# Down projection: the weight-side sums of the summed (seven-product) blocks move from the vector engine to GpSimd, with the stage-ring waits adjusted

A Trainium2 kernel in raw Bass, reviewed for correctness before it was run.

## The reference

~~~python
import jax, jax.numpy as jnp
from jax import lax
import numpy as np
D_MODEL = 2048
BATCH = 1
SEQ = 256
DEPTH = 1
HEAD_DIM = 128
MIX_WIDTH = D_MODEL
N_HEADS = MIX_WIDTH // HEAD_DIM
N_HEADS_MOBA = N_HEADS // 2
N_HEADS_DIL = N_HEADS - N_HEADS_MOBA
W_MOBA = N_HEADS_MOBA * HEAD_DIM
W_DIL = N_HEADS_DIL * HEAD_DIM
QKV_SPLITS = (W_MOBA, 2 * W_MOBA, 3 * W_MOBA, 3 * W_MOBA + W_DIL, 3 * W_MOBA + 2 * W_DIL)
ROT_DIM = HEAD_DIM // 4
ROPE_THETA = 500000.0
MOBA_BLOCK = 256
MOBA_TOPK = 3
MOBA_QCHUNK = 32
DIL_PAIRS = ((128, 1), (512, 4), (2048, 16))
DIL_BLOCK = 128
D_FF = 4 * D_MODEL
CONV_WIDTH = 3
RMS_EPS = 1e-6
SCALE = HEAD_DIM ** -0.5
NEG = -1e30
kernel_name = 'hymba_moba_dilated_convffn_block'
def rms_norm(x, g):
    xf = x.astype(jnp.float32)
    y = xf * lax.rsqrt(jnp.mean(xf * xf, axis=-1, keepdims=True) + RMS_EPS)
    return (y * g.astype(jnp.float32)).astype(x.dtype)
def partial_rope(t, positions):
    half = ROT_DIM // 2
    inv_freq = ROPE_THETA ** (-jnp.arange(half, dtype=jnp.float32) / half)
    ang = positions.astype(jnp.float32)[..., None] * inv_freq
    cos = jnp.cos(ang)[:, :, None, :]
    sin = jnp.sin(ang)[:, :, None, :]
    tr = t[..., :ROT_DIM].astype(jnp.float32)
    t1, t2 = tr[..., :half], tr[..., half:]
    rot = jnp.concatenate([t1 * cos - t2 * sin, t2 * cos + t1 * sin], axis=-1).astype(t.dtype)
    return jnp.concatenate([rot, t[..., ROT_DIM:]], axis=-1)
def moba_attention(q, k, v):
    B, S, H, Dh = q.shape
    nb = -(-S // MOBA_BLOCK)
    Sp = nb * MOBA_BLOCK
    k_top = min(MOBA_TOPK, nb - 1)
    pad = ((0, 0), (0, Sp - S), (0, 0), (0, 0))
    kbh = jnp.pad(k, pad).reshape(B, nb, MOBA_BLOCK, H, Dh).transpose(0, 3, 1, 2, 4)
    vbh = jnp.pad(v, pad).reshape(B, nb, MOBA_BLOCK, H, Dh).transpose(0, 3, 1, 2, 4)
    q_pos = jnp.arange(S, dtype=jnp.int32)
    q_blk = q_pos // MOBA_BLOCK
    qh = q.transpose(0, 2, 1, 3)
    own = jnp.broadcast_to(q_blk[None, None, :, None], (B, H, S, 1))
    own_valid = jnp.ones((B, H, S, 1), dtype=bool)
    if k_top > 0:
        k_mean = jnp.mean(kbh.astype(jnp.float32), axis=3)
        gate = jnp.einsum('bhsd,bhnd->bhsn', qh.astype(jnp.float32), k_mean)
        fully_past = jnp.arange(nb)[None, :] < q_blk[:, None]
        gate = jnp.where(fully_past, gate, NEG)
        _, top_idx = lax.top_k(gate, k_top)
        top_idx = top_idx.astype(jnp.int32)
        sel = jnp.concatenate([top_idx, own], axis=-1)
        valid = jnp.concatenate([top_idx < q_blk[:, None], own_valid], axis=-1)
    else:
        sel, valid = own, own_valid
    nsel = sel.shape[-1]
    C = MOBA_QCHUNK
    NC = S // C
    def to_chunks(t):
        return jnp.moveaxis(t.reshape((B, H, NC, C) + t.shape[3:]), 2, 0)
    bi = jnp.arange(B)[:, None, None, None]
    hi = jnp.arange(H)[None, :, None, None]
    def chunk(args):
        qc, selc, validc, posc = args
        kg = kbh[bi, hi, selc]
        vg = vbh[bi, hi, selc]
        s = jnp.einsum('bhcd,bhcjkd->bhcjk', qc, kg, preferred_element_type=jnp.float32) * SCALE
        key_pos = selc[..., None] * MOBA_BLOCK + jnp.arange(MOBA_BLOCK, dtype=jnp.int32)
        mask = validc[..., None] & (key_pos <= posc[None, None, :, None, None])
        s = jnp.where(mask, s, NEG).reshape(B, H, C, nsel * MOBA_BLOCK)
        p = jax.nn.softmax(s, axis=-1).reshape(B, H, C, nsel, MOBA_BLOCK)
        return jnp.einsum('bhcjk,bhcjkd->bhcd', p.astype(vg.dtype), vg,
                          preferred_element_type=jnp.float32)
    out = lax.map(chunk, (to_chunks(qh), to_chunks(sel), to_chunks(valid), q_pos.reshape(NC, C)))
    return jnp.moveaxis(out, 0, 2).reshape(B, H, S, Dh).transpose(0, 2, 1, 3)
def dilated_branch(q, k, v, window, dilation):
    B, S, H, Dh = q.shape
    n_back = window // dilation
    unit = dilation * DIL_BLOCK
    Sp = -(-S // unit) * unit
    L = Sp // dilation
    nblk = L // DIL_BLOCK
    def split(t):
        t = jnp.pad(t, ((0, 0), (0, Sp - S), (0, 0), (0, 0))).reshape(B, L, dilation, H, Dh)
        return t.transpose(0, 2, 3, 1, 4).reshape(B, dilation, H, nblk, DIL_BLOCK, Dh)
    def with_prev(t):
        prev = jnp.pad(t, ((0, 0), (0, 0), (0, 0), (1, 0), (0, 0), (0, 0)))[:, :, :, :-1]
        return jnp.concatenate([prev, t], axis=4)
    qs = split(q)
    kk = with_prev(split(k))
    vv = with_prev(split(v))
    s = jnp.einsum('brhnqd,brhnkd->brhnqk', qs, kk, preferred_element_type=jnp.float32) * SCALE
    qi = jnp.arange(DIL_BLOCK) + DIL_BLOCK
    ki = jnp.arange(2 * DIL_BLOCK)
    dist = qi[:, None] - ki[None, :]
    band = (dist >= 0) & (dist <= n_back)
    blk_ok = (jnp.arange(nblk)[:, None, None] > 0) | (ki[None, None, :] >= DIL_BLOCK)
    mask = band[None] & blk_ok
    s = jnp.where(mask, s, NEG)
    m = jnp.max(s, axis=-1, keepdims=True)
    p = jnp.exp(s - m)
    den = jnp.sum(p, axis=-1, keepdims=True)
    o = jnp.einsum('brhnqk,brhnkd->brhnqd', p.astype(vv.dtype), vv,
                   preferred_element_type=jnp.float32) / den
    lse = (m + jnp.log(den))[..., 0]
    o = o.reshape(B, dilation, H, L, Dh).transpose(0, 3, 1, 2, 4).reshape(B, Sp, H, Dh)[:, :S]
    lse = lse.reshape(B, dilation, H, L).transpose(0, 3, 1, 2).reshape(B, Sp, H)[:, :S]
    return o, lse
def dilated_mixture(q, k, v):
    outs, lses = [], []
    for window, dilation in DIL_PAIRS:
        o, lse = dilated_branch(q, k, v, window, dilation)
        outs.append(o)
        lses.append(lse)
    w = jax.nn.softmax(jnp.stack(lses, axis=0), axis=0)
    return jnp.sum(w[..., None] * jnp.stack(outs, axis=0), axis=0)
def conv_glu_ffn(h, w_gate, w_up, conv_w, conv_b, w_down):
    S = h.shape[1]
    g = h @ w_gate
    u = h @ w_up
    gp = jnp.pad(g, ((0, 0), (CONV_WIDTH - 1, 0), (0, 0)))
    g = conv_b + gp[:, 0:S] * conv_w[0]
    for j in range(1, CONV_WIDTH):
        g = g + gp[:, j:j + S] * conv_w[j]
    return (jax.nn.gelu(g, approximate=True) * u) @ w_down
def setup_inputs(seed: int = 0) -> dict:
    key = jax.random.key(seed)
    ks = jax.random.split(key, 14)
    f32 = jnp.float32
    def nrm(k, shape, scale):
        return jax.random.normal(k, shape, f32) * scale
    def gain(k, n):
        return 1.0 + 0.02 * jax.random.normal(k, (DEPTH, n), f32)
    return {
        'x': jax.random.normal(ks[0], (BATCH, SEQ, D_MODEL), f32),
        'positions': jnp.broadcast_to(jnp.arange(SEQ, dtype=jnp.int32), (BATCH, SEQ)),
        'attn_pre_g': gain(ks[1], D_MODEL),
        'w_qkv': nrm(ks[2], (DEPTH, D_MODEL, 3 * MIX_WIDTH), D_MODEL ** -0.5),
        'moba_out_g': gain(ks[3], W_MOBA),
        'dil_out_g': gain(ks[4], W_DIL),
        'w_o': nrm(ks[5], (DEPTH, MIX_WIDTH, D_MODEL), MIX_WIDTH ** -0.5),
        'attn_post_g': gain(ks[6], D_MODEL),
        'ffn_pre_g': gain(ks[7], D_MODEL),
        'w_gate': nrm(ks[8], (DEPTH, D_MODEL, D_FF), D_MODEL ** -0.5),
        'w_up': nrm(ks[9], (DEPTH, D_MODEL, D_FF), D_MODEL ** -0.5),
        'conv_w': nrm(ks[10], (DEPTH, CONV_WIDTH, D_FF), CONV_WIDTH ** -0.5),
        'conv_b': nrm(ks[11], (DEPTH, D_FF), 0.01),
        'w_down': nrm(ks[12], (DEPTH, D_FF, D_MODEL), D_FF ** -0.5),
        'ffn_post_g': gain(ks[13], D_MODEL),
    }
def reference(x, positions, attn_pre_g, w_qkv, moba_out_g, dil_out_g, w_o, attn_post_g,
              ffn_pre_g, w_gate, w_up, conv_w, conv_b, w_down, ffn_post_g):
    B, S, _ = x.shape
    for l in range(DEPTH):
        h = rms_norm(x, attn_pre_g[l])
        qkv = h @ w_qkv[l]
        qa, ka, va, qb, kb, vb = jnp.split(qkv, QKV_SPLITS, axis=-1)
        qa = partial_rope(qa.reshape(B, S, N_HEADS_MOBA, HEAD_DIM), positions)
        ka = partial_rope(ka.reshape(B, S, N_HEADS_MOBA, HEAD_DIM), positions)
        va = va.reshape(B, S, N_HEADS_MOBA, HEAD_DIM)
        qb = partial_rope(qb.reshape(B, S, N_HEADS_DIL, HEAD_DIM), positions)
        kb = partial_rope(kb.reshape(B, S, N_HEADS_DIL, HEAD_DIM), positions)
        vb = vb.reshape(B, S, N_HEADS_DIL, HEAD_DIM)
        oa = moba_attention(qa, ka, va).astype(x.dtype).reshape(B, S, W_MOBA)
        ob = dilated_mixture(qb, kb, vb).astype(x.dtype).reshape(B, S, W_DIL)
        mix = jnp.concatenate([rms_norm(oa, moba_out_g[l]), rms_norm(ob, dil_out_g[l])], axis=-1)
        x = x + rms_norm(mix @ w_o[l], attn_post_g[l])
        h = rms_norm(x, ffn_pre_g[l])
        y = conv_glu_ffn(h, w_gate[l], w_up[l], conv_w[l], conv_b[l], w_down[l])
        x = x + rms_norm(y, ffn_post_g[l])
    return x
_drawn_inputs = setup_inputs
def setup_inputs(seed=0):
    import zlib
    import numpy as np
    out = dict(_drawn_inputs(seed))
    spreads = {}
    factors = {'moba_out_g': 17.632,
     'dil_out_g': 16.813,
     'attn_post_g': 3.406,
     'ffn_pre_g': 3.417,
     'conv_b': 24.02,
     'ffn_post_g': 16.659}
    for name, (base, spread) in spreads.items():
        noise = np.random.default_rng([zlib.crc32(name.encode()), seed]).standard_normal(out[name].shape)
        drawn = base * np.exp(spread * noise) if base else spread * noise
        out[name] = __import__('jax').numpy.asarray(drawn.astype(out[name].dtype))
    for name, factor in factors.items():
        out[name] = (out[name] * factor).astype(out[name].dtype)
    return out
~~~

## The kernel before

This version passed the check below.

Parts that the change does not touch are left out, as marked.

~~~python
from contextlib import ExitStack
import concourse.bass as bass
from concourse import mybir
ALU = mybir.AluOpType
ACT = mybir.ActivationFunctionType
AX_X = mybir.AxisListType.X
F32 = mybir.dt.float32
F32R = mybir.dt.float32r
I32 = mybir.dt.int32
P = 128
SEQ = 256
D = 2048
DFF = 4 * D
DH = 128
HEADS = D // DH
GROUP_HEADS = HEADS // 2
GROUP_W = GROUP_HEADS * DH
TT = SEQ // P
KT = D // P
FT = DFF // P
CHUNK = 512
CT = CHUNK // P
QUADS = HEADS // CT
CHUNKS_PER_GROUP = GROUP_W // CHUNK
UNIT = 1024
RING = 4
CHUNK_UNITS = KT // 2
QUAD_UNITS = 3 * CHUNK_UNITS
OUT_CHUNKS = D // CHUNK
O_START = QUADS * QUAD_UNITS
O_UNITS = OUT_CHUNKS * CHUNK_UNITS
F_START = O_START + O_UNITS
F_ITERS = DFF // CHUNK
F_UNITS = 2 * CHUNK_UNITS
D_START = F_START + F_ITERS * F_UNITS
PASSES = 2
PAIRS = FT // 2
SUMMED = ((5, 9, 13, 17, 21, 25, 29), (4, 8, 12, 16, 20, 24, 27))
SLOTS = 6
A_SLOTS = 8
KEYS = 3 * P
SCALE = float(DH) ** -0.5
EPS = 1e-6
ROT = DH // 4
NEG = -1e30
TWO_PI_PARTS = (6.28125, 2029 / 2.0 ** 20, 3.019915981956753e-07)
ROUND_MAGIC = 12582912.0
PI = 3.1415925
# ... lines 49 to 68 left out
def layer_kernel(nc, x, positions, attn_pre_g, w_qkv, moba_dil_g, w_o, attn_post_g, ffn_pre_g,
                 w_gate, w_up, conv, w_down, ffn_post_g, identity, score_mask, key_count,
                 rope_cols, out):
    with ExitStack() as ctx:
        def sb(name, shape, dt=F32):
            return ctx.enter_context(nc.sbuf_tensor(name, shape, dt))
        def sem(name):
            return ctx.enter_context(nc.semaphore(name))
# ... lines 77 to 110 left out
        KIB = 1024
        ARENA = 80 * KIB
# ... lines 113 to 131 left out
        V = place("V", [P, TT, CHUNK])
# ... lines 133 to 174 left out
        X_PARTS = ((0, 256), (256, 512), (512, 1024), (1024, 1536), (1536, 2048))
        OPENING, WARM_UP = 3, 8
        table_warm = sb("table_warm", [P, 1])
        psum = ctx.enter_context(nc.psum_tensor("psum", [P, 8 * CHUNK], F32))
        bank = [psum[:, b * CHUNK:(b + 1) * CHUNK] for b in range(8)]
        Q_BANK, V_BANK, WARM_BANK, S_BANK, O_BANK = 0, 2, 5, 6, 7
        PAIR = 2 * P
        PAIR_UNITS = CHUNK_UNITS // 2
        PAIR_PHASES = ((0, 0), (1, 0), (0, 1), (1, 1))
        PAIR_BANKS = ((0, 1), (2, 3), (4, 5), (0, 1))
        FIRST_K_BANKS = ((4, 5), (6, 7))
        QK_ROW_BANK = (0, 4)
        HEAD_ORDER = tuple((part, 2 * pair + h) for pair in range(2) for part in range(2) for h in range(2))
        HEAD_PLACE = {head: place for place, head in enumerate(HEAD_ORDER)}
        FIRST_HEAD_AT = (12, 13, 16, 17, 18, 19, 20, 21)
        HEAD_AT = (10, 11, 14, 15, 18, 19, 20, 21)
        GATE_BANK, UP_BANK, ENTRY_BANKS = 0, 2, (2, 3, 6, 7)
        QUADRANT = 32
        SSQ_COL = KEYS
# ... lines 194 to 283 left out
        HALF = CHUNK_UNITS // 2
# ... lines 285 to 287 left out
        ATTEND_AT = (0, 4, 8, 12)
        ATTEND_TAIL = (-4, -1, 1, 3)
        GROUP_AT = 9
        LAST_CHUNK_AT = (OUT_CHUNKS - 1) * HALF
        GROUP_B_AT = OUT_CHUNKS * HALF
# ... lines 293 to 312 left out
        FRONT = 4
        T_BLOCKS = (P // QUADRANT) ** 2
# ... lines 315 to 317 left out
        WIDE_FROM = SUMMED[0][0]
        slot_of, slot_free, first_slot, last_slot, entry, entry_block = [], [], [], [], [], []
        in_turn = [(s, D_START - RING + s + 1) for s in range(RING)]
        for g, (p, q) in enumerate(blocks):
            summed = q in SUMMED[p]
            if g == WIDE_FROM:
                in_turn = [(s, 0) for s in range(RING, SLOTS)] + in_turn
            first_slot.append(len(slot_of))
            for v in range(first_slot[g], first_slot[g] + (4 if summed else 2)):
                s, free = in_turn.pop(0)
                slot_of.append(s)
                slot_free.append(free)
                in_turn.append((s, D_START + v + 1))
            last_slot.append(len(slot_of) - 1)
            entry.append(len(entry_block))
            entry_block += [g, g] if summed else [g]
        ENDS = tuple(PAIRS * p + SUMMED[p][-1] for p in range(PASSES))
        FINAL = PASSES * PAIRS - 2
        def slot_used(v):
            return D_START + v + 1
        def block_used(g):
            return slot_used(last_slot[g])
        def unit_taken(u):
            return D_START + u + 1 if u < 0 else D_START + first_slot[u // 2] + u % 2 + 1
        def sums_before(g):
            return sum(q in SUMMED[p] for p, q in blocks[:g])
        def c_bank(p, t, c):
            return bank[4 * (1 - p) + 2 * t + c]
# ... lines 346 to 356 left out
        def _(sp):
            def load(rnd, s, src, parts):
                wait_from(sp, s_lo, 4 * rnd + s - 3)
                dst = stage[s][:, :].rearrange("p (a n) -> p a n", a=parts)
                sp.dma_start(dst, src).then_inc(s_stage[s], 16)
            def load_x(q):
                cs = slice(*X_PARTS[q])
                sp.dma_start(resid[:, :, cs], x_rows[:, :, cs]).then_inc(s_x[q], 16)
            def load_half(n, kk):
                sp.dma_start(stage[n][:, kk * CHUNK:(kk + 1) * CHUNK],
                             qkv_rows[:, 2 * n + kk, 0:CHUNK]).then_inc((s_open_w[n], s_stage[n])[kk], 16)
            def load_quad(i):
                def at(part):
# ... lines 370 to 391 left out
                        kp = n % CHUNK_UNITS
                        load(rnd, s, qkv_rows[:, 2 * kp:2 * kp + 2, bass.ds(at(2), CHUNK)], 2)
            def load_constants():
                sp.dma_start(cols[:, KT:2 * KT], ffn_pre_g).then_inc(s_const, 16)
                sp.dma_start(cols[:, 2 * KT:3 * KT], moba_dil_g).then_inc(s_const, 16)
                sp.dma_start(conv_c[:, :, :], conv).then_inc(s_const, 16)
                sp.dma_start(mask_t[:, :, :], score_mask.rearrange("g p k -> p g k")).then_inc(s_const, 16)
                sp.dma_start(count_t[:, :, :], key_count.rearrange("g p k -> p g k")).then_inc(s_const, 16)
            sp.dma_start(ident[:, :], identity).then_inc(s_ident, 16)
            load_x(0)
            load_quad(0)
            load_constants()
            with sp.Fori(1, QUADS - 1) as i:
                load_quad(i)
            sp.dma_start(post_g[:, :], attn_post_g.to_broadcast((P, D))).then_inc(s_post_g, 16)
            load_quad(QUADS - 1)
            for m, (c, kp) in enumerate(o_units):
                load((O_START + m) // RING, m % RING,
                     o_rows[:, 2 * kp:2 * kp + 2, c * CHUNK:(c + 1) * CHUNK], 2)
            def load_ffn(i):
                for n in range(F_UNITS):
                    rows = gate_rows if n < CHUNK_UNITS else up_rows
                    kp = n % CHUNK_UNITS
                    load(i * (F_UNITS // RING) + F_START // RING + n // RING, n % RING,
                         rows[:, 2 * kp:2 * kp + 2, bass.ds(i * CHUNK, CHUNK)], 2)
            load_ffn(0)
            sp.dma_start(ffn_g[:, :], ffn_post_g.to_broadcast((P, D))).then_inc(s_ffn_g, 16)
            with sp.Fori(1, F_ITERS) as i:
                load_ffn(i)
            for g, (p, q) in enumerate(blocks):
                for j in range(2):
                    u = 2 * g + j
                    sp.wait_ge(s_lo, unit_taken(u - RING))
                    sp.dma_start(stage[u % RING][:, :], down_rows[:, 2 * q + j, p * UNIT:(p + 1) * UNIT]
                                 ).then_inc(s_stage[u % RING], 16)
            for t in range(TT):
                for c in (0, 2):
                    sp.wait_ge(s_res, t * OUT_CHUNKS + c + 1)
                    sp.dma_start(out_rows[:, t, c * CHUNK:(c + 1) * CHUNK],
                                 y_of(c // 2, t, c % 2)).then_inc(s_store, 16)
            sp.wait_ge(s_store, 16 * OUT_CHUNKS * TT)
        @block.scalar
        def _(act):
            act.dma_start(cols[:, 0:KT], attn_pre_g).then_inc(s_cols, 16)
            act.dma_start(pos_i[:, :], positions.to_broadcast((ROT, SEQ))).then_inc(s_rope_in, 16)
            act.dma_start(rope_c[:, :], rope_cols).then_inc(s_rope_in, 16)
            act.wait_ge(s_ones, 1)
            nc.scalar.activation(table_warm[:, :], ones[:, 0:1], ACT.Copy)
            def high_part(rnd, s):
                act.wait_ge(s_stage[s], 16 * (rnd + 1))
                wait_from(act, s_used, 4 * rnd + s - 3)
                nc.scalar.copy(w_hi[s][:, :], stage[s][:, :]).then_inc(s_hi, 1)
            def opening_high_left(n):
                act.wait_ge(s_open_w[n], 16)
                nc.scalar.copy(w_hi[n][:, 0:CHUNK], stage[n][:, 0:CHUNK]).then_inc(s_open_hi, 1)
            def opening_high_right(n):
                act.wait_ge(s_stage[n], 16)
                nc.scalar.copy(w_hi[n][:, CHUNK:UNIT], stage[n][:, CHUNK:UNIT]).then_inc(s_hi, 1)
            def opening_row_high(k):
                act.wait_ge(s_open_xT, k + 1)
                kk = k % 2
                nc.scalar.activation(hT_hi[:, k, :], opening_bank(k // 2, kk)[:, kk * SEQ:(kk + 1) * SEQ],
                                     ACT.Copy, scale=cols[:, k:k + 1]).then_inc(s_hT_hi, 1)
            def residual_high(b, done, gain):
                act.wait_ge(s_xT, done + b + 1)
                for kk in range(2):
                    k = 2 * b + kk
# ... lines 459 to 471 left out
            def attend(i, n, at):
                for h in range(CT):
                    g = i * CT + (h - CT)
                    if n == at[h] + 5:
                        act.wait_ge(s_max, g + 1)
                        for t, (a, b) in enumerate(((0, P), (P, KEYS))):
                            nc.scalar.activation(exps[:, a:b], masked[:, a:b], ACT.Exp, scale=SCALE,
                                                 bias=neg_max[:, t:t + 1]).then_inc(s_exp, 1)
# ... lines 480 to 635 left out
            def gated_high(g):
                p, q = blocks[g]
                e = entry[g]
                act.wait_ge(s_used, D_START - CHUNK_UNITS + e + 1 if e < A_SLOTS
                            else block_used(entry_block[e - A_SLOTS]))
                if p == 0:
                    act.wait_ge(s_a_out, q // 2 + 1)
                nc.scalar.copy(a_hi(e), aT[:, 2 * q:2 * q + 2, :]).then_inc(s_a_hi, 1)
            def gated_sum_high(g):
                e = entry[g] + 1
                act.wait_ge(s_used, D_START - CHUNK_UNITS + e + 1 if e < A_SLOTS
                            else block_used(entry_block[e - A_SLOTS]))
                act.wait_ge(s_a_sum, 4 * sums_before(g) + 4)
                nc.scalar.copy(a_hi(e), a_sum).then_inc(s_a_hi, 1)
            def slot_high(v, src, width=UNIT):
                if slot_free[v]:
                    act.wait_ge(s_used, slot_free[v])
                else:
                    act.wait_ge(s_a_out, F_ITERS)
                nc.scalar.copy(w_hi[slot_of[v]][:, 0:width], src).then_inc(s_hi, 1)
            def unit_high(g, j, width=UNIT):
                u = 2 * g + j
                act.wait_ge(s_stage[u % RING], 16 * ((D_START + u) // RING + 1))
                slot_high(first_slot[g] + j, stage[u % RING][:, 0:width], width)
            def sum_high(g, n):
                act.wait_ge(s_w_sum, 3 * sums_before(g) + (1, 3)[n])
                slot_high(first_slot[g] + 2 + n, w_sum[n])
            def squares(n, src):
# ... lines 664 to 667 left out
            def take_first_product(p):
                act.wait_ge(s_used, block_used(ENDS[p]))
                nc.scalar.copy(y_of(p, 0, 0), p_bank(p, 0)[:, :]).then_inc(s_p1, 1)
            for g, (p, q) in enumerate(blocks):
                gated_high(g)
                if q in SUMMED[p]:
                    unit_high(g, 0, CHUNK)
                    unit_high(g, 1)
# ... lines 676 to 678 left out
                else:
                    for j in range(2):
                        if 2 * g + j == 3:
                            up_rows_out(F_ITERS - 1)
                        if 2 * g + j == 6:
                            ffn_gelu(F_ITERS - 1)
                        unit_high(g, j)
                if g in (ENDS[0] + 3, ENDS[1] + 3):
# ... lines 687 to 697 left out
            for t in range(TT):
                for c in (1, 3):
                    act.wait_ge(s_res, t * OUT_CHUNKS + c + 1)
                    act.dma_start(out_rows[:, t, c * CHUNK:(c + 1) * CHUNK],
                                  y_of(c // 2, t, c % 2)).then_inc(s_store, 16)
        @block.gpsimd
        def _(pool):
            chain = Chain(pool, s_pool)
            nc.gpsimd.memset(ones[:, :], 1.0).then_inc(s_ones, 1)
            nc.gpsimd.memset(minus_half[:, :], -0.5).then_inc(s_half, 1)
            nc.gpsimd.memset(wait_carrier[:, :], 0.0).then_inc(s_qk_T, 1)
            nc.gpsimd.memset(sq_sum[0][:, :], 0.0).then_inc(s_sq_sum, 1)
            nc.gpsimd.memset(sq_sum[1][:, :], 0.0).then_inc(s_sq_sum, 1)
            pool.wait_ge(s_sq_sum, 2)
            pool.wait_ge(s_half, 1)
            def inverse_root(k, dst=rms_row):
                pool.wait_ge(s_var, k + 1)
                nc.gpsimd.tensor_tensor(dst[:, :], var[:, :], minus_half[:, :], ALU.pow).then_inc(s_rms, 1)
            inverse_root(0)
            pool.wait_ge(s_table, 1)
            def rotate(idx, t, h):
                sh = shuffled[h % 2]
                pool.wait_ge(s_shuf, idx + 1)
                chain.link(nc.gpsimd.tensor_tensor(t[0:ROT, h, :], t[0:ROT, h, :], rope_cos[:, :], ALU.mult))
                chain.link(nc.gpsimd.tensor_tensor(sh[:, :], sh[:, :], rope_sin[:, :], ALU.mult))
                chain.settle()
                nc.gpsimd.tensor_tensor(t[0:ROT, h, :], t[0:ROT, h, :], sh[:, :], ALU.add).then_inc(s_rope, 1)
            def add_squares(i, h, group):
                g = i * CT + (h - CT)
                pool.wait_ge(s_o_out, 2 * g + 2)
                pool.wait_ge(s_sq_sum, g + 2)
                nc.gpsimd.tensor_tensor(sq_sum[group][:, :], sq_sum[group][:, :], o_sq[h % 2][:, :],
                                        ALU.add).then_inc(s_sq_sum, 1)
            def rotate_quad(i, group):
                for place, (part, h) in enumerate(HEAD_ORDER):
                    if group is not None and place in (0, 3, 4, 6):
                        add_squares(i, (0, 3, 4, 6).index(place), group)
                    rotate(column_quads(i) * (2 * CT) + place, (qT, kT)[part], h)
            def rotate_rows(i, part):
                pool.wait_ge(s_qk_row, (i - 1) * (2 * TT) + (part + 1) * TT)
                rot = qk_rows[part].rearrange("p t (h d) -> p (t h) d", h=CT)
                sines = sin_rows.rearrange("p t h d -> p (t h) d")
                half = ROT // 2
                chain.link(nc.gpsimd.tensor_tensor(rope_part[:, :, 0:half], rot[:, :, half:ROT],
                                                   sines[:, :, 0:half], ALU.mult))
                chain.link(nc.gpsimd.tensor_tensor(rope_part[:, :, half:ROT], rot[:, :, 0:half],
                                                   sines[:, :, half:ROT], ALU.mult))
                chain.settle()
                chain.link(nc.gpsimd.tensor_tensor(rot[:, :, 0:ROT], rot[:, :, 0:ROT],
                                                   cos_rows.rearrange("p t h d -> p (t h) d"), ALU.mult))
                chain.settle()
                nc.gpsimd.tensor_tensor(rot[:, :, 0:ROT], rot[:, :, 0:ROT], rope_part[:, :, :],
                                        ALU.add).then_inc(s_rope_row, 1)
            def rotate_row_quad(i):
                add_squares(i, 0, 0)
                rotate_rows(i, 0)
                add_squares(i, 1, 0)
                add_squares(i, 2, 0)
                rotate_rows(i, 1)
                add_squares(i, 3, 0)
            rotate_quad(0, None)
            pool.wait_ge(s_row_table, 2)
            with pool.Fori(1, QUADS - 1) as i:
                chain.enter(i, 1, 6)
                rotate_row_quad(i)
            chain.leave(QUADS - 2)
            inverse_root(1, group_row)
            rotate_quad(QUADS - 1, 1)
            for h in range(CT):
                add_squares(QUADS, h, 1)
            inverse_root(2, group_row)
            def inverse_root_of(t, k):
                pool.wait_ge(s_var, k + 1)
                nc.gpsimd.tensor_tensor(rms_row[:, t:t + 1], var[:, t:t + 1], minus_half[:, t:t + 1],
                                        ALU.pow).then_inc(s_rms, 1)
            inverse_root_of(0, 3)
            inverse_root_of(1, 4)
            inverse_root(5)
            inverse_root_of(0, 6)
            inverse_root_of(1, 7)
        @block.vector
        def _(dve):
            chain = Chain(dve, s_dve)
            def low_part(rnd, s):
                dve.wait_ge(s_hi, 4 * rnd + s + 1)
                wait_from(dve, s_used, 4 * rnd + s - 3)
                nc.vector.tensor_tensor(w_lo[s][:, :], stage[s][:, :], w_hi[s][:, :].bitcast(F32),
                                        ALU.subtract).then_inc(s_lo, 1)
            def opening_low_left(n):
                dve.wait_ge(s_open_hi, n + 1)
                nc.vector.tensor_tensor(w_lo[n][:, 0:CHUNK], stage[n][:, 0:CHUNK],
                                        w_hi[n][:, 0:CHUNK].bitcast(F32), ALU.subtract).then_inc(s_open_lo, 1)
            def opening_low_right(n):
                dve.wait_ge(s_hi, n + 1)
                nc.vector.tensor_tensor(w_lo[n][:, CHUNK:UNIT], stage[n][:, CHUNK:UNIT],
                                        w_hi[n][:, CHUNK:UNIT].bitcast(F32), ALU.subtract).then_inc(s_lo, 1)
            def opening_row_low(k):
                kk = k % 2
                dve.wait_ge(s_hT_hi, k + 1)
                nc.vector.scalar_tensor_tensor(
                    out=hT_lo[:, k, :], in0=opening_bank(k // 2, kk)[:, kk * SEQ:(kk + 1) * SEQ],
                    scalar=cols[:, k:k + 1], in1=hT_hi[:, k, :].bitcast(F32),
                    op0=ALU.mult, op1=ALU.subtract).then_inc(s_hT_lo, 1)
            def residual_low(b, done, gain):
                for kk in range(2):
                    k = 2 * b + kk
                    dve.wait_ge(s_hT_hi, done + (k if b == 0 else 2 * b + 1) + 1)
                    nc.vector.scalar_tensor_tensor(
                        out=hT_lo[:, k, :], in0=rows_bank(b, kk)[:, kk * SEQ:(kk + 1) * SEQ],
                        scalar=cols[:, gain + k:gain + k + 1], in1=hT_hi[:, k, :].bitcast(F32),
                        op0=ALU.mult, op1=ALU.subtract).then_inc(s_hT_lo, 1)
            def front_row_low(t, k):
                dve.wait_ge(s_front_hi, t * FRONT + (k if k < 2 or t == 1 else FRONT - 1) + 1)
                cs, ts = slice(k % 2 * SEQ + t * P, k % 2 * SEQ + (t + 1) * P), slice(t * P, (t + 1) * P)
                nc.vector.scalar_tensor_tensor(
                    out=hT_lo[:, k, ts], in0=front_bank(t, k)[:, cs],
                    scalar=cols[:, KT + k:KT + k + 1], in1=hT_hi[:, k, ts].bitcast(F32),
                    op0=ALU.mult, op1=ALU.subtract).then_inc(s_front_lo, 1)
            def add_up(parts, t0=0, t1=TT):
                chain.link(nc.vector.tensor_reduce(sumsq[:, t0:t1], parts[:, t0:t1, :], AX_X, ALU.add))
                chain.settle()
            def mean_square_of(t):
# ... lines 820 to 834 left out
            def angles():
# ... lines 836 to 842 left out
                chain.settle()
                chain.link(nc.vector.tensor_scalar(turns[:, :], turns[:, :], ROUND_MAGIC, None, ALU.subtract))
                chain.settle()
            def reduced_angles():
# ... lines 847 to 862 left out
            def attend(i, n, at, group):
                for h in range(CT):
                    g = i * CT + (h - CT)
                    if n == at[h] + 4:
# ... lines 867 to 869 left out
                        chain.settle()
                        for t, (a, b) in enumerate(((0, P), (P, KEYS))):
                            chain.link(nc.vector.tensor_reduce(row_max[:, t:t + 1], masked[:, a:b], AX_X,
                                                               ALU.max))
# ... lines 874 to 876 left out
                    if n == at[h] + 5:
                        dve.wait_ge(s_exp, 2 * g + 2)
                        if isinstance(i, int) and i == QUADS:
                            dve.wait_ge(s_pT, g)
                        for t, (a, b) in enumerate(((0, P), (P, KEYS))):
                            chain.link(nc.vector.tensor_tensor_reduce(
                                probs[:, a:b], exps[:, a:b],
# ... lines 884 to 948 left out
            def mix_low(half):
                dve.wait_ge(s_mix_hi, half + 1)
                sl = slice(half * CT, (half + 1) * CT)
                nc.vector.tensor_tensor(mixT_lo[:, sl, :], oT[:, sl, :], mixT_hi[:, sl, :].bitcast(F32),
                                        ALU.subtract).then_inc(s_mix_lo, 1)
            ROW_STEPS = {18: (0, 0, 5), 19: (0, 5, 5), 20: (0, 10, 6), 21: (1, 0, 5), 22: (1, 5, 5), 23: (1, 10, 6)}
            def quad(i):
# ... lines 956 to 1084 left out
            def conv_tap_2(i):
                dve.wait_ge(s_gate_T, (i + 1) * T_BLOCKS)
                wait_from(dve, s_a_out, i)
                for j in range(CT):
                    nc.vector.tensor_scalar(act_g[:, j, :], gate_T[:, j, :], tap(2, j, i), tap(3, j, i),
# ... lines 1090 to 1102 left out
            def gated_rows(i):
                dve.wait_ge(s_up_T, (i + 1) * T_BLOCKS)
                dve.wait_ge(s_gelu, i + 1)
                nc.vector.tensor_tensor(aT[:, bass.ds(i * CT, CT), :], up_T[:, :, :], act_g[:, :, :],
                                        ALU.mult).then_inc(s_a_out, 1)
            for n in range(F_UNITS):
                if n < KT // 2:
# ... lines 1110 to 1136 left out
            UP_STEPS = {4: (0, 3), 5: (3, 3), 6: (6, 3), 7: (9, 3), 8: (12, 2), 9: (14, 2)}
            UP_STEPS_AT_END = {4: (0, 4), 5: (4, 4), 6: (8, 4), 7: (12, 4)}
# ... lines 1139 to 1141 left out
                if 1 <= n <= 3:
                    (conv_tap_2, conv_tap_1, conv_tap_0)[n - 1](i)
                if n in up_steps:
                    up_blocks(i, *up_steps[n])
                if n == 10:
                    gated_rows(i)
            def ffn(i):
                for n in range(F_UNITS):
                    low_part(i * (F_UNITS // RING) + F_START // RING + n // RING, n % RING)
                    gating(i - 1, n, UP_STEPS)
                    if n >= 12:
                        gate_blocks(i, 3 * (n - 12), 3)
            ffn(1)
            with dve.Fori(2, F_ITERS) as i:
                ffn(i)
            def gated_low(g):
                e, q = entry[g], blocks[g][1]
                dve.wait_ge(s_a_hi, e + 1)
                nc.vector.tensor_tensor(a_lo(e), aT[:, 2 * q:2 * q + 2, :], a_hi(e).bitcast(F32),
                                        ALU.subtract).then_inc(s_a_lo, 1)
            def gated_sum_low(g):
                e = entry[g] + 1
                dve.wait_ge(s_a_hi, e + 1)
                nc.vector.tensor_tensor(a_lo(e), a_sum, a_hi(e).bitcast(F32),
                                        ALU.subtract).then_inc(s_a_lo, 1)
            def slot_low(v, src, width=UNIT):
                dve.wait_ge(s_hi, slot_used(v))
                nc.vector.tensor_tensor(w_lo[slot_of[v]][:, 0:width], src,
                                        w_hi[slot_of[v]][:, 0:width].bitcast(F32), ALU.subtract).then_inc(s_lo, 1)
            def unit_low(g, j, width=UNIT):
                slot_low(first_slot[g] + j, stage[(2 * g + j) % RING][:, 0:width], width)
            def sums(g):
                q, k = blocks[g][1], sums_before(g)
                u = 2 * g
                a11, a21 = aT[:, 2 * q, 0:P], aT[:, 2 * q, P:SEQ]
                a12, a22 = aT[:, 2 * q + 1, 0:P], aT[:, 2 * q + 1, P:SEQ]
                s1, s2 = a_sum[:, 0, 0:P], a_sum[:, 0, P:SEQ]
                s3, s4 = a_sum[:, 1, 0:P], a_sum[:, 1, P:SEQ]
                b = stage_all[:, u % RING * UNIT:(u % RING + 2) * UNIT].rearrange("p (b n) -> p b n", b=4)
                t13 = w_sum[0].rearrange("p (b n) -> p b n", b=2)
                t1 = w_sum[0][:, 0:CHUNK]
                t2, t4 = w_sum[1][:, 0:CHUNK], w_sum[1][:, CHUNK:UNIT]
                before = [h for h, (r, m) in enumerate(blocks[:g]) if m in SUMMED[r]]
                if before:
                    dve.wait_ge(s_lo, block_used(before[-1]))
                    dve.wait_ge(s_a_lo, entry[before[-1]] + 2)
                else:
                    dve.wait_ge(s_a_out, F_ITERS)
                nc.vector.tensor_tensor(s1, a21, a22, ALU.add).then_inc(s_a_sum, 1)
                for j in range(2):
                    dve.wait_ge(s_stage[(u + j) % RING], 16 * ((D_START + u) // RING + 1))
                nc.vector.tensor_tensor(t13, b[:, 1:2, :].to_broadcast([P, 2, CHUNK]), b[:, 0:4:3, :],
                                        ALU.subtract).then_inc(s_w_sum, 1)
                dve.wait_ge(s_a_sum, 4 * k + 1)
                nc.vector.tensor_tensor(s2, s1, a11, ALU.subtract).then_inc(s_a_sum, 1)
                dve.wait_ge(s_w_sum, 3 * k + 1)
                nc.vector.tensor_tensor(t2, b[:, 3, :], t1, ALU.subtract).then_inc(s_w_sum, 1)
                nc.vector.tensor_tensor(s3, a21, a11, ALU.subtract).then_inc(s_a_sum, 1)
                dve.wait_ge(s_w_sum, 3 * k + 2)
                nc.vector.tensor_tensor(t4, b[:, 2, :], t2, ALU.subtract).then_inc(s_w_sum, 1)
                dve.wait_ge(s_a_sum, 4 * k + 2)
                nc.vector.tensor_tensor(s4, a12, s2, ALU.subtract).then_inc(s_a_sum, 1)
            def joint_products(p):
                dve.wait_ge(s_p1, p + 1)
                u1, u2, u3, u4 = y_of(p, 0, 0), y_of(p, 1, 1), y_of(p, 1, 0), y_of(p, 0, 1)
                nc.vector.tensor_tensor(u2, p_bank(p, 2)[:, :], u1, ALU.add).then_inc(s_joint, 1)
                dve.wait_ge(s_joint, 4 * p + 1)
                nc.vector.tensor_tensor(u3, p_bank(p, 3)[:, :], u2, ALU.add).then_inc(s_joint, 1)
                nc.vector.tensor_tensor(u4, p_bank(p, 1)[:, :], u2, ALU.add).then_inc(s_joint, 1)
                dve.wait_ge(s_joint, 4 * p + 3)
                nc.vector.tensor_tensor(u2, p_bank(p, 1)[:, :], u3, ALU.add).then_inc(s_joint, 1)
            def add_products(p, t, c):
                dve.wait_ge(s_joint, 4 * p + 4)
                nc.vector.tensor_tensor(y_of(p, t, c), c_bank(p, t, c)[:, :], y_of(p, t, c),
                                        ALU.add).then_inc(s_y_sum, 1)
            def scale_by_gain(n):
                p, t, c = n // 4, n // 2 % 2, n % 2
                cs = slice((2 * p + c) * CHUNK, (2 * p + c + 1) * CHUNK)
                dve.wait_ge(s_d_sq, n + 1)
                src = c_bank(1, 1, c)[:, :] if n >= 3 * TT else y_of(p, t, c)
                nc.vector.tensor_tensor(y_of(p, t, c), src, ffn_g[:, cs], ALU.mult).then_inc(s_d_out, 1)
            for g, (p, q) in enumerate(blocks):
                if q in SUMMED[p]:
                    sums(g)
                    gated_low(g)
                    unit_low(g, 0, CHUNK)
                    gated_sum_low(g)
                    unit_low(g, 1)
                    for n in range(2):
                        slot_low(first_slot[g] + 2 + n, w_sum[n])
                else:
                    gated_low(g)
                    for j in range(2):
                        unit_low(g, j)
                        if g < 4:
                            gating(F_ITERS - 1, 2 * g + j, UP_STEPS_AT_END)
                if g == 3:
                    gated_rows(F_ITERS - 1)
                if g in (ENDS[0] + 3, ENDS[1] + 3):
                    joint_products(0 if g == ENDS[0] + 3 else 1)
                if g == PAIRS + 2:
                    dve.wait_ge(s_used, block_used(PAIRS - 1))
                    for t in range(TT):
                        for c in range(2):
                            add_products(0, t, c)
                    dve.wait_ge(s_ffn_g, 16)
                if g == PAIRS + 3:
                    for n in range(2 * TT):
                        scale_by_gain(n)
            dve.wait_ge(s_used, block_used(FINAL - 1))
            dve.wait_ge(s_joint, 8)
            for c in range(2):
# ... lines 1254 to 1275 left out
        def _(pe):
# ... lines 1277 to 1314 left out
            def opening_half(n, kk):
                pe.wait_ge(s_hT_hi, 2 * n + kk + 1)
                pe.wait_ge((s_open_hi, s_hi)[kk], n + 1)
                opening_products(n, kk, w_hi, hT_hi, n == 0 and kk == 0)
                pe.wait_ge((s_open_lo, s_lo)[kk], n + 1)
                opening_products(n, kk, w_lo, hT_hi)
                pe.wait_ge(s_hT_lo, 2 * n + kk + 1)
                return opening_products(n, kk, w_hi, hT_lo)
            def column_unit(rnd, s, kp, first_bank):
                pe.wait_ge(s_lo, 4 * rnd + s + 1)
                for kk in range(2):
                    k = 2 * kp + kk
# ... lines 1327 to 1336 left out
            def pair_unit(rnd, s, kq, banks):
                pe.wait_ge(s_lo, 4 * rnd + s + 1)
                for kk in range(4):
                    k = 4 * kq + kk
# ... lines 1341 to 1350 left out
            def front_unit(n, t):
                pe.wait_ge(s_lo, F_START + n + 1)
                ts = slice(t * P, (t + 1) * P)
                for kk in range(2):
# ... lines 1355 to 1363 left out
            def row_unit(rnd, s, kp, banks, hi, lo, last, tiles=range(TT)):
                pe.wait_ge(s_lo, 4 * rnd + s + 1)
                for kk in range(2):
                    k = 2 * kp + kk
# ... lines 1368 to 1563 left out
            ROWS = tuple(slice(t * P, (t + 1) * P) for t in range(TT))
            COLS = tuple(slice(c * CHUNK, (c + 1) * CHUNK) for c in range(2))
            def plain_block(g):
# ... lines 1567 to 1569 left out
                for j in range(2):
                    v = first_slot[g] + j
                    pe.wait_ge(s_lo, slot_used(v))
                    for t in range(TT):
                        for n, (a, w) in enumerate(((a_lo(e), w_hi), (a_hi(e), w_lo), (a_hi(e), w_hi))):
# ... lines 1575 to 1579 left out
            def summed_block(g):
# ... lines 1581 to 1586 left out
                pe.wait_ge(s_a_lo, e + 1)
                pe.wait_ge(s_lo, slot_used(v))
                rows_product(p_bank(p, 0), e, d, left, 0, t0, start).then_inc(s_used, 1)
                pe.wait_ge(s_lo, slot_used(v + 1))
                rows_product(c_bank(p, 0, 0), e, c, left, 1, t0, False)
                pe.wait_ge(s_a_lo, e + 2)
                rows_product(c_bank(p, 0, 1), e + 1, c, right, 1, t1, False).then_inc(s_used, 1)
                pe.wait_ge(s_lo, slot_used(v + 2))
                rows_product(p_bank(p, 1), e + 1, a, left, 0, t0, start)
                rows_product(p_bank(p, 3), e + 1, a, right, 1, t0, start).then_inc(s_used, 1)
                pe.wait_ge(s_lo, slot_used(v + 3))
                rows_product(p_bank(p, 2), e + 1, b, left, 0, t1, start)
                rows_product(c_bank(p, 1, 0), e, b, right, 1, t1, False).then_inc(s_used, 1)
            for g, (p, q) in enumerate(blocks[:FINAL]):
                if p == 0 and q == SUMMED[0][0]:
                    pe.wait_ge(s_gate_row, F_ITERS * TT)
                    pe.wait_ge(s_up_row, F_ITERS * TT)
                if p == 1 and q == 0:
                    pe.wait_ge(s_joint, 4)
# ... lines 1606 to 1611 left out
            for t in range(TT):
                for c in range(2):
                    if t == 1:
                        pe.wait_ge(s_in_bank, c + 1)
                    for g in (FINAL, FINAL + 1):
                        for j in range(2):
                            v = first_slot[g] + j
                            if t == 0 and c == 0:
                                pe.wait_ge(s_a_lo, entry[g] + 1)
                                pe.wait_ge(s_lo, slot_used(v))
                            ins = rows_product(c_bank(1, t, c), entry[g], slot_of[v], COLS[c], j, ROWS[t], False)
                    ins.then_inc(s_down, 1)
# ... lines 1624 to 1626 left out
def _shape_constants():
# ... lines 1628 to 1637 left out
    rope = np.stack([np.tile(freq, 2), np.repeat(np.float32([-1, 1]), half)], axis=1).astype(np.float32)
    return np.eye(P, dtype=np.float32), mask, count.astype(np.float32), rope
def kernel(x, positions, attn_pre_g, w_qkv, moba_out_g, dil_out_g, w_o, attn_post_g,
# ... lines 1641 to 1664 left out
    for name, a in arrays.items():
        a = np.ascontiguousarray(a)
        feeds[f"in_{name}"] = a
        args.append(nc.dram_tensor(f"in_{name}", a.shape, mybir.dt.from_np(a.dtype), kind="ExternalInput").ap())
    args.append(nc.dram_tensor("out", (SEQ, D), F32, kind="ExternalOutput").ap())
# ... lines 1670 to 1673 left out
~~~

## The change

In the down projection, each summed block needs three subtractions over the staged weights and one addition and three subtractions over the activations, and all of them ran on the vector engine. The change gives the weight subtractions to GpSimd, which is otherwise idle there, in a new `weight_sums(g)` that keeps the same operands and the same `s_w_sum` counts. The activation sums stay on the vector engine. The loader now also waits for `s_w_sum` before it refills a stage slot that GpSimd reads.

~~~diff
--- before.py
+++ after.py
@@ -421,8 +421,11 @@
             for g, (p, q) in enumerate(blocks):
                 for j in range(2):
                     u = 2 * g + j
                     sp.wait_ge(s_lo, unit_taken(u - RING))
+                    before = (u - RING) // 2
+                    if u >= RING and blocks[before][1] in SUMMED[blocks[before][0]]:
+                        sp.wait_ge(s_w_sum, 3 * sums_before(before) + 3)
                     sp.dma_start(stage[u % RING][:, :], down_rows[:, 2 * q + j, p * UNIT:(p + 1) * UNIT]
                                  ).then_inc(s_stage[u % RING], 16)
             for t in range(TT):
                 for c in (0, 2):
@@ -772,8 +775,30 @@
                                         ALU.pow).then_inc(s_rms, 1)
             inverse_root_of(0, 3)
             inverse_root_of(1, 4)
             inverse_root(5)
+            def weight_sums(g):
+                u, k = 2 * g, sums_before(g)
+                b = stage_all[:, u % RING * UNIT:(u % RING + 2) * UNIT].rearrange("p (b n) -> p b n", b=4)
+                t13 = w_sum[0].rearrange("p (b n) -> p b n", b=2)
+                t1 = w_sum[0][:, 0:CHUNK]
+                t2, t4 = w_sum[1][:, 0:CHUNK], w_sum[1][:, CHUNK:UNIT]
+                before = [h for h, (r, m) in enumerate(blocks[:g]) if m in SUMMED[r]]
+                if before:
+                    pool.wait_ge(s_lo, block_used(before[-1]))
+                else:
+                    pool.wait_ge(s_a_out, F_ITERS)
+                for j in range(2):
+                    pool.wait_ge(s_stage[(u + j) % RING], 16 * ((D_START + u) // RING + 1))
+                nc.gpsimd.tensor_tensor(t13, b[:, 1:2, :].to_broadcast([P, 2, CHUNK]), b[:, 0:4:3, :],
+                                        ALU.subtract).then_inc(s_w_sum, 1)
+                pool.wait_ge(s_w_sum, 3 * k + 1)
+                nc.gpsimd.tensor_tensor(t2, b[:, 3, :], t1, ALU.subtract).then_inc(s_w_sum, 1)
+                pool.wait_ge(s_w_sum, 3 * k + 2)
+                nc.gpsimd.tensor_tensor(t4, b[:, 2, :], t2, ALU.subtract).then_inc(s_w_sum, 1)
+            for g, (p, q) in enumerate(blocks):
+                if q in SUMMED[p]:
+                    weight_sums(g)
             inverse_root_of(0, 6)
             inverse_root_of(1, 7)
         @block.vector
         def _(dve):
@@ -1171,35 +1196,21 @@
             def unit_low(g, j, width=UNIT):
                 slot_low(first_slot[g] + j, stage[(2 * g + j) % RING][:, 0:width], width)
             def sums(g):
                 q, k = blocks[g][1], sums_before(g)
-                u = 2 * g
                 a11, a21 = aT[:, 2 * q, 0:P], aT[:, 2 * q, P:SEQ]
                 a12, a22 = aT[:, 2 * q + 1, 0:P], aT[:, 2 * q + 1, P:SEQ]
                 s1, s2 = a_sum[:, 0, 0:P], a_sum[:, 0, P:SEQ]
                 s3, s4 = a_sum[:, 1, 0:P], a_sum[:, 1, P:SEQ]
-                b = stage_all[:, u % RING * UNIT:(u % RING + 2) * UNIT].rearrange("p (b n) -> p b n", b=4)
-                t13 = w_sum[0].rearrange("p (b n) -> p b n", b=2)
-                t1 = w_sum[0][:, 0:CHUNK]
-                t2, t4 = w_sum[1][:, 0:CHUNK], w_sum[1][:, CHUNK:UNIT]
                 before = [h for h, (r, m) in enumerate(blocks[:g]) if m in SUMMED[r]]
                 if before:
-                    dve.wait_ge(s_lo, block_used(before[-1]))
                     dve.wait_ge(s_a_lo, entry[before[-1]] + 2)
                 else:
                     dve.wait_ge(s_a_out, F_ITERS)
                 nc.vector.tensor_tensor(s1, a21, a22, ALU.add).then_inc(s_a_sum, 1)
-                for j in range(2):
-                    dve.wait_ge(s_stage[(u + j) % RING], 16 * ((D_START + u) // RING + 1))
-                nc.vector.tensor_tensor(t13, b[:, 1:2, :].to_broadcast([P, 2, CHUNK]), b[:, 0:4:3, :],
-                                        ALU.subtract).then_inc(s_w_sum, 1)
                 dve.wait_ge(s_a_sum, 4 * k + 1)
                 nc.vector.tensor_tensor(s2, s1, a11, ALU.subtract).then_inc(s_a_sum, 1)
-                dve.wait_ge(s_w_sum, 3 * k + 1)
-                nc.vector.tensor_tensor(t2, b[:, 3, :], t1, ALU.subtract).then_inc(s_w_sum, 1)
                 nc.vector.tensor_tensor(s3, a21, a11, ALU.subtract).then_inc(s_a_sum, 1)
-                dve.wait_ge(s_w_sum, 3 * k + 2)
-                nc.vector.tensor_tensor(t4, b[:, 2, :], t2, ALU.subtract).then_inc(s_w_sum, 1)
                 dve.wait_ge(s_a_sum, 4 * k + 2)
                 nc.vector.tensor_tensor(s4, a12, s2, ALU.subtract).then_inc(s_a_sum, 1)
             def joint_products(p):
                 dve.wait_ge(s_p1, p + 1)
~~~

## The check

The check is the build for the chip, then a run in the instruction-level simulator with its race detector on. The run must end, and the outputs must be finite and agree with the reference within bounds. The ways it can end:

A. it passes
B. a data race: two accesses to the same memory (SBUF, PSUM or DRAM) that nothing orders, a PSUM bank conflict among them
C. a semaphore race: a wait that different increments can meet, or an increment or clear that is not ordered with a wait and can change what the wait sees
D. deadlock or hang: instructions wait on each other for ever, whether the build finds the cycle, the simulator stops, or the run times out
E. NaN or inf turns up in an output or on the way
F. wrong values: finite, but they differ from the reference by more than the check allows
G. a read of memory that was never written or still holds another tile's data, or an access out of bounds
H. the build refuses the kernel: no space, an operand or instruction that the hardware rules do not allow, or a check of the builder such as low-precision accumulation
I. the chip stops the program with an error

## The review, before the run

**Stage ring, the largest new hazard.** GpSimd now reads `stage_all`, so `s_lo` alone no longer shows that a slot is free. Unit `u` overwrites unit `u - RING`, which belongs to block `(u - 4) // 2 = g - 2`. The added line waits for `3 * sums_before(before) + 3` when that block is summed.
- For g=5 (units 10, 11), the refills are units 14 and 15, and both wait for `s_w_sum >= 3`. The third increment is on `t4`, the last reader.
- The last summed block is g=59, and its slots are refilled at g=61, so it is covered too.
- For `u < RING` the test short-circuits.

**Stage data arrival.** GpSimd waits on both `s_stage[(u + j) % RING]`. D_START is 384, a multiple of 4, and `u` is even, so both units share the quotient. The vector engine lost this wait, but `slot_low` waits on `s_hi`, which ScalarE raises after its own `s_stage` wait.

**w_sum, read after write.** GpSimd writes it. ScalarE reads it after `3k + 1` or `3k + 3`. The vector engine reads it after `s_hi` for that slot, so it is ordered through ScalarE. Between GpSimd instructions, `t2` waits for `3k + 1` before reading `t1`, and `t4` waits for `3k + 2` before reading `t2`. No reliance on GpSimd program order remains.

**w_sum, write after read.** The next `t13` waits for `s_lo >= block_used(before[-1])`. That count is the vector engine's last `slot_low` on `w_sum[1]`, which itself follows both ScalarE copies and all three GpSimd increments.

**a_sum.** The vector engine keeps the wait `s_a_lo >= entry + 2`, which follows `gated_sum_low` and, through `s_a_hi`, ScalarE's read. The `s_lo` wait it lost protected only `w_sum`. `s2` waits for `4k + 1`. `s4` needs `s2`, the second increment, and waits for `4k + 2`. `s2` and `s3` may both be in flight at that wait, but they come from one in-order engine.

**Semaphore ownership.** Every visible `s_w_sum` increment now comes from GpSimd, three per summed block in the same block order. `s_a_sum` stays on the vector engine with four. No wait can be met by increments of two engines.

**Deadlock.** For g=5, GpSimd needs `s_a_out >= 16`, raised on the vector engine at g=3, and units 10 and 11. Those loads wait only for the low parts of block 3. The loader stalls on `s_w_sum >= 3` at unit 14, after everything GpSimd needs was issued. For g=9 GpSimd needs block 5's last low part, which needs `s_hi`, which needs `s_w_sum >= 3`, already possible. The smallest gap between summed blocks is 3, and the loader looks back 2. `inverse_root_of(0, 6)` now queues behind all sums. It serves the final norm, which needs both passes, so nothing earlier waits on it.

**Operand rules and numerics.** All operands are fp32 SBUF. The step-0 broadcast and the `0:4:3` view are ordinary free-dimension steps. No PSUM operand reaches GpSimd. The subtractions and their order are unchanged.

**Least trusted place: what shares memory with `w_sum`.** Its placement is in omitted lines. Over the FFN buffers, `s_a_out >= F_ITERS` suffices: `gated_rows` has by then waited for `s_gelu` and `s_up_T`, and the vector engine is in order.

The doubtful window is g=36. Previously the vector engine reached `sums(36)` after `scale_by_gain` had waited on `s_d_sq` at g=35. GpSimd does not wait on that. If the output of `squares` for pass 0 landed on `w_sum`, the ordering would be gone. No visible line suggests this overlap, and `w_sum` is live in both passes. The `y_of` tiles of pass 1 are written only after `s_used >= block_used(ENDS[1])`, which follows every `w_sum` access.

PSUM traffic is untouched. PE still takes its order from `s_lo`, `s_a_lo` and `s_joint`.

Chances: A 87%, B 6%, C 1.5%, D 2%, E 0.5%, F 1%, G 0.5%, H 1%, I 0.5%.

Forecast: A.

## The result

The version passed the check. It also gave the right result on a Trainium2 chip.

## An earlier try

An earlier version of this change failed with a data race:

~~~text
RaceCondition: Single-core race (core 0)
WRITE(stage) without proper synchronization with prior op READ(stage) which is Pool instruction #97, but this WRITE is only synchronized with Pool instructions through #96. The current op is SDMA packets on HWDGE queue of SP (qSPDynamicHW) engines 0,1,2,3,4,5,6,7,8,9,10,11,12,13,14,15 (#414 on engine 0).
Prior Instruction I-2781 :  PL TensorTensor wait:S[stage_full3]>=1584 out=[dt.float32@up_T_set:[[1024, 128], [1, 1024]]] in=[dt.float32@stage_set+2560:[[4096, 128], [0, 2], [1, 512]], dt.float32@stage_set+2048:[[4096, 128], [1536, 2], [1, 512]]] op=AluOpType.subtract  update:S[weight_sums_ready]++1
Current Instruction I-658 :  SP DMACopy wait:S[w_lo_ready]>=395 out=[dt.float32@stage_set+2048:[[4096, 128], [1, 1024]]] in=[dt.float32@in_w_down_set+3670016:[[2048, 128], [1, 1024]]] queue=qSPDynamicHW mode=Copy oob_is_err=True cce_op=AluOpType.bypass single_packet=False ant_dge_precooked=True  update:S[stage_full2]+=16
~~~

From that version to this one:

~~~diff
--- before.py
+++ after.py
@@ -416,18 +416,21 @@
                          rows[:, 2 * kp:2 * kp + 2, bass.ds(i * CHUNK, CHUNK)], 2)
             load_ffn(0)
             sp.dma_start(ffn_g[:, :], ffn_post_g.to_broadcast((P, D))).then_inc(s_ffn_g, 16)
             with sp.Fori(1, F_ITERS) as i:
                 load_ffn(i)
             for g, (p, q) in enumerate(blocks):
                 for j in range(2):
                     u = 2 * g + j
                     sp.wait_ge(s_lo, unit_taken(u - RING))
+                    before = (u - RING) // 2
+                    if u >= RING and blocks[before][1] in SUMMED[blocks[before][0]]:
+                        sp.wait_ge(s_w_sum, 3 * sums_before(before) + 3)
                     sp.dma_start(stage[u % RING][:, :], down_rows[:, 2 * q + j, p * UNIT:(p + 1) * UNIT]
                                  ).then_inc(s_stage[u % RING], 16)
             for t in range(TT):
                 for c in (0, 2):
                     sp.wait_ge(s_res, t * OUT_CHUNKS + c + 1)
                     sp.dma_start(out_rows[:, t, c * CHUNK:(c + 1) * CHUNK],
                                  y_of(c // 2, t, c % 2)).then_inc(s_store, 16)
             sp.wait_ge(s_store, 16 * OUT_CHUNKS * TT)
         @block.scalar
~~~

## Which parts matter

Each of these was run through the same check:

- the change without its part at lines 425 to 425 (from `sp.dma_start(stage[u % RING][:, :], down_rows[:, 2 * q + j, p * UNIT:(`) of the kernel before: failed with a data race ("RaceCondition: Single-core race (core 0) / WRITE(stage) without proper synchronization with prior op READ(stage) which is Pool instruction #97, but this WRITE is only synchronized with Pool instructions through #96. The current op is SDMA packets on HWDGE queue of SP (qSPDynamicHW) engines 0,1,2,3,4,5,6,7,8,9,10,11,12,13,14,15 (#414 on engine 0). / Prior Instruction I-2781 :  PL TensorTensor wait:S[stage_full3]>=1584 out=[dt.float32@up_T_set:[[1024, 128], [1, 1024]]] in=[dt.float32@stage_set+2560:[[4096, 128], [0, 2], [1, 512]], dt.float32@stage_set+2048")
- the change without its part at lines 776 to 776 (from `inverse_root_of(0, 6)`) of the kernel before: deadlocked ("DeadlockException: Deadlock detected! / simulate(): machine quiescent with 43 timeline(s) still parked — deadlock: /   core 0 I-1953: parked on SemWait { wait: SyncWait { sync_type: semaphore, id: 182, ant_name: Some("weight_sums_ready"), wait_mode: sem_ge_imm, wait_value: Some(1), wait_reg: None }, receive_overhead_ns: 4 }")

## Why

**Refilling a stage slot while GpSimd still reads it.** The earlier try shows this was the real danger. The old order came from the vector engine alone: `sums(g)` ran before `unit_low` there, so an `s_lo` increment from `unit_low` also lay behind the weight subtractions. Once those subtractions run on GpSimd, the `s_lo` counts that the loader waits for before the refill say nothing about them.

The report fits block g=5. With `D_START` = 384 and five plain blocks of two slots each, `first_slot[5]` is 10. `unit_taken(10)` is then 384 + 10 + 0 + 1 = 395, the value in `wait:S[w_lo_ready]>=395`. The write is therefore unit 14, into slot 14 % 4 = 2 (`stage_set+2048`). The prior reader waits for `stage_full3` >= 1584, which is 16 * ((384 + 10) // 4 + 1). Its operands are those of the `t13` subtraction for units 10 and 11.

`unit_low(g, 0, CHUNK)` reads only the left half of unit 10. Among the visible stage readers, that unit's right half (`stage_set+2560`) is read only by `t13`.

The passing version adds `sp.wait_ge(s_w_sum, 3 * sums_before(before) + 3)`. For u=14, `before` is 5 and the wait is for 3, the increment on `t4`. For slot 2 the last GpSimd reader is already `t13`; for slot 3 it is `t4`, which reads `b[:, 2, :]`. One wait of 3k + 3 serves both. A wait of 3k + 1 would leave the refill of slot 3 unordered with `t2` and `t4` (not run). The run without this part failed with the same race, so the line is necessary.

**Producing `s_w_sum` at all.** The run without the GpSimd part parked on `weight_sums_ready` with value 1. The visible wait with that value is ScalarE's `act.wait_ge(s_w_sum, 3 * sums_before(g) + (1, 3)[n])` for g=5, n=0. In code order ScalarE reaches it after `unit_high(g, 0, CHUNK)` and `unit_high(g, 1)`. No holder exists in that version: the vector engine's increments are deleted and none replaces them. It is a missing producer, not a cycle.

**Placing the sums on GpSimd.** They stand after `inverse_root(5)` and before `inverse_root_of(0, 6)`, and the run ended. For g=5, GpSimd needs `s_a_out` >= 16 and units 10 and 11. The loader issues those before it stops at unit 14 for `s_w_sum` >= 3. The loader looks back 2 blocks, to units it has already issued, so it never waits for a sum whose staged inputs it still holds back.

**Reusing `w_sum`.** The next `t13` waits with `pool.wait_ge(s_lo, block_used(before[-1]))`. That is the vector engine's last `slot_low` on `w_sum[1]`, which lies behind both ScalarE copies. In the visible code the `s_stage` waits give the same order by a longer way: the loader issues unit 2g only after `s_lo` counts a unit of block g - 2, and the previous summed block lies at least 3 back, so its last `slot_low` comes earlier on the vector engine. For g=9 the loader waits for 401, while `block_used(5)` is 398. The line states the order directly; a version without it was not run.

**First use of `w_sum`.** The report prints the output of `t13` as `up_T_set`, so `w_sum[0]` lies in the FFN's `up_T` buffer. `gated_rows` reads `up_T` and then raises `s_a_out`; `pool.wait_ge(s_a_out, F_ITERS)` holds GpSimd until the last such read. This used to be engine order plus the same wait on the vector engine; on GpSimd the wait is all that is visible. A version without it was not run.

**Chained GpSimd operations.** `t2` waits for 3k + 1 before reading `t1`, and `t4` waits for 3k + 2 before reading `t2`. The operands and their order are those of the old code, so the numerics do not move.

**Not settled.** The memory behind `w_sum[1]` is not printed. No run left out the removal on the vector engine, and no time is shown, so whether the move gains anything is open.

## On a chip

The same version gave the right result on a Trainium2 chip, so what remains open is time. The Trainium skill's "GPSIMD Engine Reference" puts a two-input elementwise operation at about twice the vector engine's time and has the two engines share SBUF interfaces, so the moved subtractions can block or be blocked by the vector engine's own; no timing is shown.

## The review in hindsight

The forecast of A was right. The deciding step was the first one: "GpSimd now reads `stage_all`, so `s_lo` alone no longer shows that a slot is free." It then worked the added wait out for units 14 and 15 against `s_w_sum >= 3`. The earlier try, which lacked that wait, raced at unit 14, and the run without the line raced in the same way.

The place named as least trusted, the memory under `w_sum`, turned out harmless. The race report shows `w_sum[0]` in `up_T`, which is the case the review had closed with "`s_a_out >= F_ITERS` suffices". The other worry, an overlap with the output of `squares` at g=36, could not be closed from the visible lines; the race detector found nothing there.

The deadlock trace also held: the loader stops only after units 10 and 11 were issued. No real flaw in the reasoning appears.

## What to carry to other kernels

When work moves from one engine to another, list every semaphore that used to cover it only because the old engine ran in order, and give each buffer it reads a wait on the new engine's own count, or on a count that lies behind it, before the buffer is refilled. Here the loader's wait on the vector engine's count stopped covering the moved reads, and both runs without the new wait raced. Check the producer side too: the run with the old increments removed and no new ones deadlocked on the first wait. Where one count stands for several readers of a ring, wait for the last of them.
